# A change to a kernel

A Trainium2 kernel in Tile. Each change is traced through the code before it is run; then its result is given, and at the end why.

## The inputs

From the reference program:

~~~python
D_MODEL = 1024
BATCH = 1
SEQ = 512
DEPTH = 2
ATTN_WIDTH = D_MODEL // 2
RNN_WIDTH = D_MODEL - ATTN_WIDTH
DIFF_HEAD_DIM = 64
N_DIFF_HEADS = ATTN_WIDTH // (2 * DIFF_HEAD_DIM)
V_HEAD_DIM = 2 * DIFF_HEAD_DIM
ROT_DIM = DIFF_HEAD_DIM // 4
ROPE_THETA = 500000.0
LRU_BLOCK = 64
N_LRU_BLOCKS = RNN_WIDTH // LRU_BLOCK
CONV_WIDTH = 4
LRU_C = 8.0
D_FF = 4 * D_MODEL
PLE_DIM = 256
Q_BLOCK = 128
EPS = 1e-6
IN_WIDTH = 3 * ATTN_WIDTH + 2 * RNN_WIDTH
GRID_W = 64
CTX_LEN = 256
N_MIXERS = 3
F32 = jnp.float32
M_EXPAND = 2
M_DI = M_EXPAND * D_MODEL
M_HEADDIM = 64
M_NH = M_DI // M_HEADDIM
M_NG = 8
M_HPG = M_NH // M_NG
M_NS = 128
M_CONV_W = 5
M_CHUNK = 128
M_CONV_CH = M_DI + 2 * M_NG * M_NS
M_IN = M_DI + M_CONV_CH + 2 * M_NH
A_HEADDIM = 64
A_NH = D_MODEL // A_HEADDIM
A_NKV = 4
A_REP = A_NH // A_NKV
A_W = A_NH * A_HEADDIM
A_KW = A_NKV * A_HEADDIM
A_IN = 2 * A_W + 2 * A_KW
A_QBLOCK = 128
ROPE_BASE = 10000.0
S_DI = D_MODEL
S_GROUP = 16
S_NG = S_DI // S_GROUP
def setup_inputs(seed=0):
    out = dict(first_inputs(seed))
    for name, value in second_inputs(seed + 1).items():
        if name != "x":
            out[name + "_2"] = value
    return out
def setup_inputs(seed=0):
    import zlib
    import numpy as np
    out = dict(_drawn_inputs(seed))
    spreads = {}
    factors = {'lam_q': 4.287,
     'b_gate_a': 8.0,
     'b_gate_x': 8.0,
     'g_ple': 7.429,
     'ctx_2': 4.517,
     'norm_w_2': 6.307,
     'final_norm_w_2': 23.142,
     'm_conv_b_2': 7.127,
     'm_d_2': 200.0,
     'm_norm_w_2': 8.0,
     'a_q_norm_2': 8.0,
     'a_k_norm_2': 8.0}
    for name, (base, spread) in spreads.items():
        noise = np.random.default_rng([zlib.crc32(name.encode()), seed]).standard_normal(out[name].shape)
        drawn = base * np.exp(spread * noise) if base else spread * noise
        out[name] = jnp.asarray(drawn.astype(out[name].dtype))
    for name, factor in factors.items():
        out[name] = (out[name] * factor).astype(out[name].dtype)
    return out
~~~

## The kernel

This version passes the check below. Parts that the changes do not touch are left out, as marked.

~~~python
import math
from contextlib import ExitStack
from collections import deque
from itertools import chain, cycle, islice
import numpy as np
import concourse.bacc as bacc
import concourse.bass as bass
import concourse.tile as tile
from concourse import mybir
F32 = mybir.dt.float32
# ... lines 11 to 16 stand in the diff
PSUM = bass.MemoryType.PSUM
DRAM = bass.MemoryType.DRAM
S = 512
D = 1024
KT = D // 128
EPS = 1e-6
NEG = -1e30
TWO_PI_A = 6.28125
TWO_PI_B = 1.93500518798828125e-3
TWO_PI_C = 2 * math.pi - TWO_PI_A - TWO_PI_B
ROUND = 12582912.0
class Weights:
# ... lines 29 to 33 left out
    def _load(self):
        i = self.nload
        kk, mm, srcs = self.specs[i]
        raw = self.pool.tile([128, kk, mm], F32, name="wraw", tag="wraw", bufs=3)
        for m0, src in srcs:
            self.nc.sync.dma_start(raw[:, :, m0:m0 + src.shape[2]], src)
        self.raw[i] = raw
        self.nload += 1
    def _split(self):
        i = self.nsplit
        kk, mm, _ = self.specs[i]
        raw = self.raw.pop(i)
        hi = self.pool.tile([128, kk, mm], F32R, name="whi", tag="whi", bufs=2)
        lo = self.pool.tile([128, kk, mm], F32R, name="wlo", tag="wlo", bufs=2)
        self.nc.scalar.activation(hi, raw, AF.Copy)
        self.nc.gpsimd.tensor_sub(lo, raw, hi)
        self.parts[i] = (hi, lo)
# ... lines 51 to 63 left out
def run(steps):
    for _ in steps:
        pass
def weave(main, side, per):
    due = 0.0
    for _ in main:
# ... lines 70 to 73 left out
def block(w, k0, kk, m0, mm):
    return w[k0 * 128:(k0 + kk) * 128, m0:m0 + mm].rearrange("(k p) m -> p k m", p=128)
class Net:
    def __init__(self, tc, t, ctx):
        self.tc, self.nc, self.t = tc, tc.nc, t
        nc = self.nc
        self.cst = ctx.enter_context(tc.tile_pool(name="cst", bufs=1))
        self.wp = ctx.enter_context(tc.tile_pool(name="wp", bufs=1))
        self.xp = ctx.enter_context(tc.tile_pool(name="xp", bufs=1))
        self.sm = ctx.enter_context(tc.tile_pool(name="sm", bufs=2))
# ... lines 84 to 88 left out
    def bank(self, use):
        i = next(self.uses[use])
        pool, n = (self.psa if 3 < i < 8 else self.psb), 512 if i < 8 else 1024
        return pool.tile([128, n], F32, name="bank%d" % i, tag="bank%d" % i)
# ... lines 93 to 101 left out
    def mmb(self):
        return self.bank("mm")
    def aux(self):
        return self.bank("aux")
    def consts(self):
        nc, t = self.nc, self.t
        idx = self.xp.tile([128, 128], I32, name="idx", tag="sq", bufs=2)
        nc.gpsimd.iota(idx, pattern=[[1, 128]], base=0, channel_multiplier=-1)
        self.ident = self.cst.tile([128, 128], F32, name="ident")
        nc.vector.tensor_scalar(self.ident, idx, 0.0, None, op0=OP.is_equal)
        self.ident_b = self.cst.tile([128, 128], BF16, name="ident_b")
        nc.vector.tensor_copy(self.ident_b, self.ident)
        self.mask = self.cst.tile([128, 128], BF16, name="mask")
        nc.vector.tensor_scalar(self.mask, idx, 0.0, NEG, op0=OP.is_gt, op1=OP.mult)
# ... lines 116 to 119 left out
    def col(self, name, j=0):
        o = self.t["col_at"][name] + j
        return self.cols[:, o:o + 1]
    def rsqrt(self, ss, n, scale):
        v = self.sm.tile([128, n], F32, name="rs_v", tag="rs_v%d" % n)
        self.nc.vector.tensor_scalar(v, ss, scale, EPS, op0=OP.mult, op1=OP.add)
        return self.newton(v, n)
    def newton(self, v, n, pool=None):
        nc = self.nc
        sh = self.sm.tile([128, n], I32, name="rs_s", tag="rs_s%d" % n)
        nc.vector.tensor_scalar(sh, v.bitcast(I32), 1, None, op0=OP.logical_shift_right)
        y = (pool or self.sm).tile([128, n], F32, name="rs_y", tag="rs_y%d" % n)
        nc.vector.tensor_scalar(y.bitcast(I32), sh, -1.0, float(0x5F3759DF), op0=OP.mult, op1=OP.add)
        a = self.sm.tile([128, n], F32, name="rs_a", tag="rs_a%d" % n)
        for i in range(3):
            nc.vector.scalar_tensor_tensor(a, y, -0.5, y, op0=OP.mult, op1=OP.mult)
            nc.vector.tensor_mul(a, a, v)
            nc.vector.scalar_tensor_tensor(y, a, 1.5, y, op0=OP.add, op1=OP.mult)
        return y
    def sums(self, *accs):
        self.accs = [(pool.tile([128, S], F32, name="acc", tag=tag, bufs=1), gain) for pool, tag, gain in accs]
    def square(self, k, h):
        nc = self.nc
        for acc, gain in self.accs:
            sq = self.xp.tile([128, S], F32, name="sq", tag="sq", bufs=2) if k else acc
            self.square_by = nc.scalar.activation(sq, h, AF.Square, scale=self.col(gain, k) if gain else 1.0)
            if k:
                nc.vector.tensor_add(acc, sq, acc)
    def norm(self, h, gain):
        nc = self.nc
        hi, lo = [], []
        for k in range(KT):
            g = self.col(gain, k)
            xh = self.xp.tile([128, S], F32R, name="xh", tag="xh%d" % k)
            xl = self.xp.tile([128, S], F32R, name="xl", tag="xl%d" % k)
            nc.scalar.activation(xh, h[k], AF.Copy, scale=g)
            nc.vector.scalar_tensor_tensor(xl, h[k], g, xh, op0=OP.mult, op1=OP.subtract)
            hi.append(xh)
            lo.append(xl)
        return hi, lo
    def colsums(self, *accs):
        pc, i = self.aux(), 0
        for acc in accs:
# ... lines 163 to 166 left out
    def stats(self, acc, scale, pool=None):
# ... lines 168 to 170 left out
    def spread(self, rc, n, pool=None):
        nc = self.nc
        pb = self.aux()
        dg = self.xp.tile([128, 4, 128], F32, name="dg", tag="sq", bufs=2)
# ... lines 175 to 180 left out
    def mm3(self, out, lh, ll, rh, rl, start, stop):
        mm = self.nc.tensor.matmul
        mm(out, lh, rh, start=start, stop=False)
        mm(out, lh, rl, start=False, stop=False)
        mm(out, ll, rh, start=False, stop=stop)
    def channels(self, hi, lo, kks, evac, nm=2):
# ... lines 187 to 210 left out
    def tokens(self, blocks, evac):
        ps = [self.mmb() for _ in blocks]
        nb = len(blocks)
        for c in range(4):
# ... lines 215 to 217 left out
            for n, (j, i) in enumerate(order):
                hi, lo, b = blocks[i]
# ... lines 220 to 290 left out
        nc.vector.reduce_sum(dots, lq, axis=AX)
# ... lines 292 to 310 left out
    def softplus(self, x, n, sign, pool):
        nc = self.nc
        mk = lambda nm: pool.tile([x.shape[0], n], F32, name="sp_" + nm, tag="sp_%s%d" % (nm, n))
        e, s, s2, p = mk("e"), mk("s"), mk("s2"), mk("p")
# ... lines 315 to 401 left out
        for _ in steps:
# ... lines 403 to 410 left out
        for _, j in order:
            next(parts[j][0], None)
            yield
    def rope_out(self, mp, b, p, rc, parts):
        nc = self.nc
        if b % 2:
            tok = self.xp.tile([128, 8, 64], F32, name="tok", tag="sq", bufs=2)
        else:
            tok = mp.tile([128, 8, 64], F32, name="tok", tag="tok", bufs=2)
# ... lines 420 to 422 left out
        cs = self.cos[:, b, None, :].to_broadcast([128, 8, 8])
# ... lines 424 to 430 left out
        def turn():
            pt = self.aux().rearrange("p (h q) -> p h q", h=4)
# ... lines 433 to 439 left out
    def heads(self, l, mp, qk, v):
# ... lines 441 to 443 left out
        for i in range(len(units) + 3):
# ... lines 445 to 449 left out
            if 0 < i <= len(units):
                hd, b = units[i - 1]
                pe, w = done[hd, b], (b + 1) * 128
                pt = self.aux()
# ... lines 454 to 456 left out
                x = self.ap.tile([128, S], F32, name="pt", tag=("ah%d" if hd % 2 else "al%d") % (4 + b))
# ... lines 458 to 462 left out
            if i > 2 and i % 4 == 2:
                pt = self.aux()
# ... lines 465 to 468 left out
    def scores(self, l, mp, qk, b, sums):
# ... lines 470 to 473 left out
        for c in range(2):
# ... lines 475 to 477 left out
            mm = nc.tensor.matmul
# ... lines 479 to 491 left out
    def values(self, l, mp, hd, pts, v, sums):
        nc = self.nc
        po = self.aux().rearrange("p (b e) -> p b e", b=4)
        es = slice(hd * 128, (hd + 1) * 128)
        for b in range(4):
            for kb in range(b + 1):
                nc.tensor.matmul(po[:, b], pts[b][:, kb * 128:(kb + 1) * 128], v[:, kb, es], start=kb == 0, stop=kb == b)
        r0 = self.sm.tile([128, 4], F32, name="r0")
        nc.vector.reciprocal(r0, sums[:, 0])
        ss = self.sm.tile([128, 4], F32, name="ss")
        sq = mp.tile([128, 128], F32, name="osq", tag="osq", bufs=2)
        for b in range(4):
            nc.scalar.activation(sq, po[:, b], AF.Square, scale=r0[:, b:b + 1], accum_out=ss[:, b:b + 1])
        r = self.rsqrt(ss, 4, 1.0 / 128)
        nc.vector.tensor_mul(r, r, r0)
        on = mp.tile([128, 4, 128], F32, name="on")
        for b in range(4):
            nc.vector.scalar_tensor_tensor(on[:, b], po[:, b], r[:, b:b + 1], self.gsub[:, l],
                                           op0=OP.mult, op1=OP.mult)
        return on
    def split2(self, k, src, eng=None):
# ... lines 513 to 521 left out
    def recur(self, l, mp, xr, hs, gh, gl):
        nc = self.nc
        mk = lambda nm, dt=F32, bufs=1: mp.tile([128, S], dt, name="l" + nm, tag="l" + nm, bufs=bufs)
# ... lines 525 to 543 left out
            a = self.xp.tile([128, S], F32, name="la", tag="acc", bufs=1) if j % 2 else mk("a")
# ... lines 545 to 577 left out
    def mlp(self, l, h):
        nc = self.nc
        xh, xl = self.norm(h, "g_mlp%d" % l)
        _, rb = self.stats(self.accs[0][0], 1.0 / D)
        ctx = ExitStack()
        mp = ctx.enter_context(self.tc.tile_pool(name="mlp%d" % l, bufs=1))
# ... lines 584 to 610 left out
    def ple(self, l, h):
        nc, t = self.nc, self.t
        ctx = ExitStack()
        mp = ctx.enter_context(self.tc.tile_pool(name="ple%d" % l, bufs=1))
# ... lines 615 to 621 left out
        _, rb = self.stats(self.accs[0][0], 1.0 / D)
# ... lines 623 to 644 left out
    def first(self):
# ... lines 646 to 648 left out
        self.banks(mm=(4, 5, 6, 7), sc=(0, 1), aux=(2, 3))
# ... lines 650 to 652 left out
        for k in range(KT):
# ... lines 654 to 657 left out
            h.append(x)
        self.sums((self.xp, "acc", None))
# ... lines 660 to 666 left out
    def mods(self, l, mp):
        nc, t = self.nc, self.t
        c = mp.tile([128, 2, D], F32, name="mc")
        nc.scalar.dma_start(c, t["cond"].partition_broadcast(128))
        th = mp.tile([128, 2, D], F32, name="mth")
        nc.scalar.activation(th, c, AF.Tanh, scale=0.5)
        nc.vector.scalar_tensor_tensor(th, th, 1.0, c, op0=OP.add, op1=OP.mult)
        raw = self.cst.tile([128, 2, 24], F32, name="mraw", tag="mraw")
        mod = self.cst.tile([128, 2, 24], F32, name="mod%d" % l)
        for j in range(24):
            w = mp.tile([128, D], F32, name="mw", tag="mw", bufs=2)
            nc.scalar.dma_start(w, t["mod_wT"][l, j * 128:(j + 1) * 128])
            for v in range(2):
                junk = mp.tile([128, D], F32, name="mj", tag="mj", bufs=1)
                nc.vector.scalar_tensor_tensor(junk, w, 0.5, th[:, v], op0=OP.mult, op1=OP.mult,
                                               accum_out=raw[:, v, j:j + 1])
            if j == 23:
# ... lines 684 to 688 left out
                for v in range(2):
                    nc.vector.scalar_tensor_tensor(gs[:, v], mod[:, v, 8:16], 1.0, self.cols[:, o:o + 8],
                                                   op0=OP.add, op1=OP.mult)
# ... lines 692 to 696 left out
            yield
    def modulate(self, h, n, r, l, v, xh, xl, tmp, tag):
        nc = self.nc
        for k in range(KT):
# ... lines 701 to 703 left out
            nc.scalar.activation(xh[k], u, AF.Identity, bias=sh)
            nc.vector.scalar_tensor_tensor(xl[k], u, sh, xh[k], op0=OP.add, op1=OP.subtract)
    def context(self, l):
        nc, t = self.nc, self.t
        if l == 0:
            self.pool("xc", side="right")
            p = self.pool("ct", side="right")
# ... lines 711 to 715 left out
        acc = p.tile([128, 256], F32, name="acc", tag="acc")
        for k in range(KT):
            sq = p.tile([128, 256], F32, name="sq", tag="sq", bufs=2) if k else acc
            nc.scalar.activation(sq, hc[k], AF.Square)
            if k:
                nc.vector.tensor_add(acc, sq, acc)
        rc, rb = self.stats(acc, 1.0 / D, p)
# ... lines 723 to 725 left out
        if l == 0:
            self.close("ct")
    def latent0(self):
        nc = self.nc
        h = self.h
        acc, ac2 = self.accs[0][0], self.accs[1][0]
        pc = self.colsums(acc, ac2)
        v = self.sm.tile([128, 8], F32, name="v2")
        nc.vector.tensor_scalar(v[:, :4], pc[:, :4], 1.0 / D, EPS, op0=OP.mult, op1=OP.add)
        nc.vector.tensor_scalar(v[:, 4:], v[:, :4], EPS, None, op0=OP.mult)
        nc.vector.scalar_tensor_tensor(v[:, 4:], pc[:, 4:8], 1.0 / D, v[:, 4:], op0=OP.mult, op1=OP.add)
        r = self.r_first = self.newton(v, 8, self.cst)
        rb2 = self.spread(r[:, 4:], 4)
        xh = [self.xp.tile([128, S], F32R, name="xh", tag="xh%d" % k) for k in range(KT)]
        xl = [self.xp.tile([128, S], F32R, name="xl", tag="xl%d" % k) for k in range(KT)]
        self.modulate(h, S, rb2, 0, 0, xh, xl, self.xp, "sq")
        self.xlat = xh, xl
    def second_specs(self):
        t, sp = self.t, []
        w = t["m_in_w"]
        tile_ = lambda w, k0, m0: sp.append((8, 128, [(0, block(w, k0, 8, m0, 128))]))
        dt = block(w, 0, 8, 6144, 64)
        sp.append((8, 128, [(0, dt), (64, dt)]))
# ... lines 749 to 754 left out
        for ms in ((0, 1, 2), (3, 4, 5), (6, 7)):
            for half in range(2):
                for m in ms:
                    tile_(t["m_out_w"], 8 * half, 128 * m)
        w = t["a_in_w"]
        tok = lambda m0: [sp.append((2, 512, [(0, block(w, k0, 2, m0, 512))])) for k0 in (0, 2, 4, 6)]
        gate8 = lambda m0: [tile_(w, 0, 1536 + m) for m in (m0, m0 + 128)]
        gate = lambda m0: [sp.append((4, 256, [(0, block(w, k0, 4, 1536 + m0, 256))])) for k0 in (0, 4)]
        out = lambda k0, kk, mm: [sp.append((kk, mm, [(0, block(t["a_out_w"], k0, kk, m0, mm))])) for m0 in range(0, D, mm)]
        tok(1024), tok(1024), tok(0), tok(512), gate(0), gate(256), gate8(512), gate8(768)
        out(0, 4, 256), out(4, 2, 512), out(6, 1, 1024), out(7, 1, 1024)
        return sp
    def both(self, k0, ev_c, ev_l, parts, ops, last=True):
# ... lines 768 to 770 left out
        if k0 == 0:
            parts[:] = [self.mmb()]
        for k in range(8):
            self.mm3(parts[0][:, :256], wh[:, k], wl[:, k], ch[k], cl[k], k0 + k == 0, last and k == 7)
        if last:
            ev_c(parts[0][:, :256])
        yield
        if k0 == 0:
            parts.append(self.mmb())
        for k in range(8):
            self.mm3(parts[1], wh[:, k], wl[:, k], xh[k], xl[k], k0 + k == 0, last and k == 7)
            if k == 3:
                yield
        if last:
            ev_l(parts[1])
        yield
    def mamba(self):
        nc, t = self.nc, self.t
        self.close("ap", "res")
        self.banks(mm=(4, 5, 6), py=(7,), sc=(0, 1), aux=(2, 3))
        mp = self.pool("mp")
        xh, xl = self.xlat
        ops = (xh, xl, self.xch, self.xcl)
# ... lines 794 to 805 stand in the diff
            u = self.padded(mp)
            o = mp.tile([128, 770], F32, name=tag, tag=tag, bufs=bufs)
            out.append(o)
            def ev_c(p):
                nc.scalar.activation(u[:, 2:258], p, AF.Copy)
            def ev_l(p):
                nc.scalar.activation(u[:, 260:772], p, AF.Copy)
# ... lines 813 to 819 stand in the diff
                def f(p):
                    nc.scalar.activation(th[:, c], p, AF.Tanh, scale=0.5)
                    nc.vector.scalar_tensor_tensor(z[:, c], th[:, c], 1.0, p, op0=OP.add, op1=OP.mult)
                return f
            yield from self.both(0, ev(slice(0, 256)), ev(slice(256, 768)), [], ops)
        x = mp.tile([128, 768], F32, name="dx", tag="xs", bufs=4)
        ev = lambda c: lambda p: nc.scalar.activation(x[:, c], p, AF.Identity, bias=self.col("m_dt_bias"))
        run(self.both(0, ev(slice(0, 256)), ev(slice(256, 768)), [], ops))
        self.steps(mp, x)
        ssd, sz = iter(()), []
        for g in range(8):
            xs, bc = [], []
            slot = [conv(2 * g, "xs", 4, xs), conv(2 * g + 1, "xs", 4, xs), conv(16 + g, "bt", 1, bc), conv(24 + g, "ct", 2, bc)]
            if g:
                slot = [gate(sz), gate(sz)] + slot
            weave(chain(*slot), ssd, self.SSD_STEPS / 18)
            run(ssd)
            sz = []
            ssd = self.ssd(mp, g, bc, xs, sz)
        weave(chain(gate(sz), gate(sz)), ssd, self.SSD_STEPS / 6)
# ... lines 840 to 842 left out
        nc = self.nc
        u = mp.tile([128, 774], F32, name="cu", tag="cu", bufs=2)
        nc.gpsimd.memset(u[:, 0:2], 0.0)
        nc.gpsimd.memset(u[:, 258:260], 0.0)
        nc.gpsimd.memset(u[:, 772:774], 0.0)
        return u
    def conv(self, mp, tile_, u, o):
        nc = self.nc
        a = mp.tile([128, 770], F32, name="ca", tag="ca", bufs=2)
        w = lambda i: self.hcw[:, 32 * i + tile_:32 * i + tile_ + 1]
# ... lines 853 to 865 stand in the diff
        nc.scalar.activation(e, e, AF.Exp)
        q = _log1p_poly()
        nc.vector.tensor_scalar(p, e, q[-1], None, op0=OP.mult)
        for c in q[-2::-1]:
            nc.vector.scalar_tensor_tensor(p, p, c, e, op0=OP.add, op1=OP.mult)
        nc.vector.scalar_tensor_tensor(p, x, 0.0, p, op0=OP.max, op1=OP.add)
        dt = p
        a = tp.tile([128, 1], F32, name="da")
        nc.scalar.activation(a, self.col("m_a_log"), AF.Exp)
        nc.vector.tensor_scalar(a, a, -1.0, None, op0=OP.mult)
        keep = mk("keep").rearrange("p (c s) -> p c s", c=6)
        nc.gpsimd.memset(keep, 1.0)
        nc.gpsimd.memset(keep[:, :, 0:1], 0.0)
        da, la = mk("a"), mk("l")
        nc.vector.tensor_scalar(da, dt, a, None, op0=OP.mult)
        nc.vector.tensor_tensor_scan(la, keep.rearrange("p c s -> p (c s)"), da, 0.0, op0=OP.mult, op1=OP.add)
        tot = tp.tile([128, 6], F32, name="tot")
        c3 = lambda v: v.rearrange("p (c s) -> p c s", c=6)
        nc.vector.tensor_copy(tot, c3(la)[:, :, 127])
        tb = tot[:, :, None].to_broadcast([128, 6, 128])
        for r in (slice(32, 64), slice(96, 128)):
            nc.vector.tensor_sub(da[r], da[r], la[r])
            nc.vector.tensor_add(c3(la)[r], c3(da)[r], tb[r])
        ld = e
        nc.vector.tensor_scalar(ld, dt, 1e-37, None, op0=OP.max)
        nc.scalar.activation(ld, ld, AF.Ln)
# ... lines 892 to 915 stand in the diff
        nc.tensor.matmul(pd[:, :384], self.ones[:64], dg.rearrange("p a b -> p (a b)"), start=True, stop=True)
        self.cdec = mp.tile([128, 6, 64], F32, name="cdec")
        nc.scalar.activation(self.cdec.rearrange("p a b -> p (a b)"), pd[:, :384], AF.Copy)
    def ssd(self, mp, g, bc, xs, sz):
        nc = self.nc
        mm = nc.tensor.matmul
# ... lines 922 to 928 stand in the diff
        xtok = mp.tile([128, 6, 256], F32, name="xtok", tag="xtok")
# ... lines 930 to 935 stand in the diff
                prev[d][b] = a
        wts, yos, pys = {}, {}, {}
        def T_x(c0):
            pt = self.aux()
            for c in range(2):
                for j in range(2):
                    nc.tensor.transpose(pt[:, (2 * c + j) * 128:(2 * c + j + 1) * 128], xs[j][:, tk(c0 + c)], self.ident)
            nc.scalar.activation(flat(xtok[:, c0:c0 + 2]), pt, AF.Copy)
        def T_b(c0, n):
            pt = self.aux()
            for c in range(n):
                nc.tensor.transpose(pt[:, c * 128:(c + 1) * 128], bt[:, tk(c0 + c)], self.ident)
            nc.scalar.activation(flat(btok[:, c0:c0 + n]), pt[:, :n * 128], AF.Copy)
        def CB(c0, n):
            p = self.aux()
# ... lines 951 to 965 stand in the diff
                    tmp = mp.tile([128, 256], F32, name="car", tag="car", bufs=1)
                    f = self.cdec[:, b, 32 * d + 4 * g:32 * d + 4 * g + 4]
# ... lines 968 to 989 stand in the diff
            p = self.aux().rearrange("p (d e) -> p d e", d=2)
            ds = [d for d in range(2) if c in prev[d]]
            for d in ds:
                mm(p[:, d], ct[:, tk(c)], st[:, prev[d][c], d], start=True, stop=True)
            yo = yos[c] = mp.tile([128, 2, 256], F32, name="yo", tag="yo", bufs=2)
            for d in ds:
# ... lines 996 to 1001 stand in the diff
                pys[c0] = self.bank("py").rearrange("p (j s) -> p j s", j=2)
            py, cc = pys[c0], slice((c - c0) * 128, (c - c0) * 128 + 128)
            d0 = 0 if c in prev[0] else 1
            for j in range(2):
                for r in range(2):
                    i = 2 * j + r
                    mm(py[r * 64:(r + 1) * 64, j, cc], xtok[:, c, i * 64:(i + 1) * 64], wts[c][:, i], start=True, stop=False)
                mm(py[:, j, cc], yos[c][:, d0, j * 128:(j + 1) * 128], self.ident, start=False, stop=True)
            if c == c0:
# ... lines 1011 to 1025 stand in the diff
        yield
        T_x(0), T_x(2)
        yield
        T_x(4), T_b(0, 4)
        s0, s1 = S(0), S(1)
        yield
        T_b(4, 2), E(1, 0)
        yield
        s0(), E(1, 1)
        s5 = S(5)
        yield
        s1(), CB(0, 4)
        s4 = S(4)
        yield
        s5(), E(2, 0), W(0)
        s3 = S(3)
        yield
        s4(), E(2, 1), W(1)
        s2 = S(2)
        yield
        s3(), CB(4, 2), W(2)
        yield
        s2(), E(3, 0)
        yield
        E(3, 1), carry(), W(3)
        yield
        O(0), O(1)
        yield
        Y(0), O(2), E(4, 0)
        yield
        Y(1), E(4, 1), W(4)
        yield
        O(3), Y(2)
        yield
        Y(3), O(4)
        yield
        E(5, 0), E(5, 1), O(5), W(5)
        yield
        Y(4)
        yield
        Y(5)
    def mamba_out(self):
        nc, t = self.nc, self.t
        def operands(half, lat, ctx, tg):
            ops = [[pl.tile([128, n], F32R, name="yx", tag=tag % k) for k in range(KT)]
                   for pl, n, tag in ((lat, S, tg + "h%d"), (lat, S, tg + "l%d"), (ctx, 256, "xch%d"), (ctx, 256, "xcl%d"))]
            for k in range(KT):
                y = self.yst.tile([128, 768], F32, name="oy", tag="oy", bufs=2)
                nc.scalar.dma_start(y, self.y_dram[8 * half + k])
                g = self.col("m_norm_w", 8 * half + k)
                for hi, lo, v in ((ops[0][k], ops[1][k], y[:, 256:]), (ops[2][k], ops[3][k], y[:, :256])):
                    nc.scalar.activation(hi, v, AF.Copy, scale=g)
                    nc.vector.scalar_tensor_tensor(lo, v, g, hi, op0=OP.mult, op1=OP.subtract)
            return ops
        first = operands(0, self.xp, self.xc, "x")
        self.close("mp")
        self.banks(mm=(4, 5, 6, 7, 0, 1), aux=(2, 3))
# ... lines 1083 to 1087 left out
        self.sums((self.xp, "acc", None))
        parts = [[] for _ in range(8)]
# ... lines 1090 to 1098 left out
        for k in range(KT):
            nc.vector.scalar_tensor_tensor(h[k], h[k], self.col("g_final", k), rb, op0=OP.mult, op1=OP.mult)
# ... lines 1101 to 1103 left out
        def add(m, v, r, hh, n):
            def f(p):
                u = op.tile([128, S], F32, name="ou", tag="ou", bufs=2)
                nc.vector.tensor_mul(u[:, :n], p, r)
                nc.vector.scalar_tensor_tensor(hh[m], u[:, :n], self.mod[0][:, v, 16 + m:17 + m], hh[m],
                                               op0=OP.mult, op1=OP.add)
# ... lines 1110 to 1112 left out
        for ms in groups:
# ... lines 1114 to 1116 left out
            todo = [self.both(8, add(m, 1, rbc, hc, 256), add(m, 0, rb, h, S), parts[m], second) for m in ms]
# ... lines 1118 to 1124 left out
    def latent1(self):
        h = self.h
        _, rb = self.stats(self.accs[0][0], 1.0 / D)
        xh = [self.xp.tile([128, S], F32R, name="xh", tag="xh%d" % k) for k in range(KT)]
        xl = [self.xp.tile([128, S], F32R, name="xl", tag="xl%d" % k) for k in range(KT)]
        self.modulate(h, S, rb, 1, 0, xh, xl, self.xp, "sq")
        self.xlat = xh, xl
    def attention(self):
        nc, t = self.nc, self.t
        xh, xl = self.xlat
        ap = self.pool("at")
# ... lines 1136 to 1139 left out
        nc.scalar.dma_start(gn, t["qk_norm"].partition_broadcast(128))
        tabs = []
        for i in range(2):
            tb = wk.tile([128, 4, 2, 64], F32, name="tab%d" % i)
            nc.vector.tensor_mul(tb[:, :, 0], tab[:, :, 0], gn[:, i:i + 1, :].to_broadcast([128, 4, 64]))
# ... lines 1145 to 1151 left out
            tabs.append(tb)
# ... lines 1153 to 1156 left out
        def normed(src, nh, b, tb):
            sq = wk.tile([128, 8, 64], F32, name="hsq", tag="hsq", bufs=2)
            x = wk.tile([128, 8, 64], F32, name="hx", tag="hx", bufs=3)
            f = lambda v: v[:, :nh].rearrange("p h d -> p (h d)")
            nc.scalar.activation(f(x), src, AF.Copy)
            nc.scalar.activation(f(sq), src, AF.Square)
            ss = self.sm.tile([128, nh], F32, name="hss", tag="hss%d" % nh)
            nc.vector.reduce_sum(ss, sq[:, :nh], axis=AX)
            r = self.rsqrt(ss, nh, 1.0 / 64)
            o = wk.tile([128, 8, 64], F32, name="ho", tag="ho", bufs=4)
            if tb is None:
                nc.gpsimd.tensor_mul(o[:, :nh], x[:, :nh], gn[:, 1:2, :].to_broadcast([128, nh, 64]))
            else:
                nc.gpsimd.tensor_mul(o[:, :nh], x[:, :nh], tb[:, b, 0:1].to_broadcast([128, nh, 64]))
                sv = tb[:, b, 1].rearrange("p (a f d) -> p a f d", a=2, f=2)
                for a in range(2):
                    for e in range(2):
                        q = lambda v, e: v[:, :nh].rearrange("p h (a f d) -> p h a f d", a=2, f=2)[:, :, a, e]
                        nc.vector.tensor_mul(q(sq, e), q(x, 1 - e),
                                             sv[:, a, e][:, None, :].to_broadcast([128, nh, 16]))
                nc.vector.tensor_add(o[:, :nh], o[:, :nh], sq[:, :nh])
            nc.vector.tensor_mul(o[:, :nh], o[:, :nh], r[:, :, None].to_broadcast([128, nh, 64]))
            return o
        def doubled(o, h0, n):
            d = wk.tile([128, 4, 2, 64], F32, name="hd", tag="hd", bufs=2)
            nc.scalar.activation(d[:, :n], o[:, h0:h0 + n, None, :].to_broadcast([128, n, 2, 64]), AF.Copy)
            pt = self.aux()
            for i in range(n):
                nc.tensor.transpose(pt[:, i * 128:(i + 1) * 128], d[:, i].rearrange("p a d -> p (a d)"), self.ident)
            return pt
        def kv(b, p):
            nc.scalar.activation(vt[:, b], p[:, 256:], AF.Copy)
            o = normed(p[:, :256], 4, b - 2, None if b < 2 else tabs[1])
            def turn():
                src = doubled(o, 0, 4).rearrange("p (h q) -> p h q", h=4)
                s = slice(b * 128, (b + 1) * 128)
                nc.scalar.activation(kh[:, :, s], src, AF.Copy)
                nc.vector.tensor_sub(kl[:, :, s], src, kh[:, :, s])
            self.todo.append(turn)
        def queries(half):
            def ev(b, p):
                o = normed(p, 8, b, tabs[0])
                def turn(i):
                    q, s = qt[2 * half + i], slice(b * 128, (b + 1) * 128)
                    src = doubled(o, 4 * i, 4).rearrange("p (h q) -> p h q", h=4)
                    nc.scalar.activation(q[:, :, s], src, AF.Copy)
                    nc.vector.tensor_sub(q[64:, :, s], src[64:], q[64:, :, s])
# ... lines 1204 to 1206 left out
        def gate_pair(nm):
            def ev(m, p):
                g = ag.tile([128, S], F32, name="ag", tag="ag", bufs=4)
                th = ag.tile([128, S], F32, name="gth", tag="gth", bufs=1)
                nc.scalar.activation(th, p, AF.Tanh, scale=0.5)
# ... lines 1212 to 1220 left out
        self.banks(mm=(0, 1, 2, 3), aux=(6, 7))
# ... lines 1222 to 1236 left out
        self.banks(mm=(4, 5), aux=(6, 7))
# ... lines 1238 to 1242 left out
        self.banks(mm=(4,), sc=(8, 9), aux=(5, 6), py=(7,))
# ... lines 1244 to 1252 left out
        def last_part():
            ps, w = [], {k: self.w.next() for k in (6, 7)}
            def mm(k, i):
                s = slice(i * 128, (i + 1) * 128)
                self.mm3(ps[i], w[k][0][:, 0, s], w[k][1][:, 0, s], *o2[k], k == 6, k == 7)
            for i in range(8):
                ps.append(self.mmb())
                if i < 5:
                    mm(6, i)
            for i in range(8):
                if i > 4:
                    mm(6, i)
                mm(7, i)
                gate, h = self.mod[1][:, 0, 16 + i:17 + i], self.h[i]
                if i in (1, 3, 5):
                    u = wk.tile([128, S], F32, name="ou", tag="ptt", bufs=4)
                    nc.scalar.activation(u, ps[i], AF.Copy, scale=gate)
                    nc.gpsimd.tensor_add(h, u, h)
                else:
                    nc.vector.scalar_tensor_tensor(h, ps[i], gate, h, op0=OP.mult, op1=OP.add)
                self.square(i, h)
        def scores(hd, b):
            kv_ = hd // 4
            sc = self.bank("sc")
            qs = qt[kv_][:, hd % 4, b * 128:(b + 1) * 128]
            for c in (slice(0, 512), slice(512, 768)):
                nc.tensor.matmul(sc[:, c], qs, kh[:, kv_, c], start=True, stop=False)
                nc.tensor.matmul(sc[:, c], qs, kl[:, kv_, c], start=False, stop=True)
            mx = self.sm.tile([128, 1], F32, name="mx1")
            nc.vector.reduce_max(mx, sc[:, :768], axis=AX)
            nc.vector.tensor_scalar(mx, mx, -0.125, None, op0=OP.mult)
            su = self.sm.tile([128, 1], F32, name="su1")
            pe = wk.tile([128, 768], F32, name="pe2", tag="pe2", bufs=3)
            nc.scalar.activation(pe, sc[:, :768], AF.Exp, bias=mx, scale=0.125, accum_out=su)
# ... lines 1287 to 1289 left out
        def turned(pe):
            pt = wk.tile([128, 6, 128], F32, name="ptt", tag="ptt", bufs=4)
            for c0, n in ((0, 4), (4, 2)):
                pp = self.aux()
                for c in range(n):
                    nc.tensor.transpose(pp[:, c * 128:(c + 1) * 128], pe[:, (c0 + c) * 128:(c0 + c + 1) * 128], self.ident)
                dst = pt[:, c0:c0 + n].rearrange("p c q -> p (c q)")
                if n == 4:
                    nc.scalar.activation(dst, pp[:, :n * 128], AF.Copy)
                else:
                    nc.vector.tensor_copy(dst, pp[:, :n * 128])
            return pt
        def attend():
# ... lines 1303 to 1305 left out
            for i in range(len(units) + 2):
# ... lines 1307 to 1311 left out
                if i >= 3 and i % 2:
                    j, b, _ = units[i - 3]
                    if b == 0:
                        po = self.bank("py")
# ... lines 1316 to 1320 left out
                    if b == 3:
# ... lines 1322 to 1324 left out
                        lo = ag.tile([128, S], F32R, name="ol", tag="ol%d" % (j % 4))
                        nc.scalar.activation(hi, u, AF.Copy)
                        nc.vector.tensor_sub(lo, u, hi)
                        o2[j] = (hi, lo)
                yield
# ... lines 1330 to 1341 left out
        self.banks(mm=(4, 0, 1, 2, 3, 5, 6, 7), aux=(5, 6))
        self.sums((self.xp, "acc", None))
        last_part()
        self.close("wk", "at", "ag")
    def finish(self):
        nc, t = self.nc, self.t
        _, rb = self.stats(self.accs[0][0], 1.0 / D)
        with self.tc.issue_after(self.square_by.ins):
            for k in range(KT):
                nc.scalar.activation(self.h[k], self.h[k], AF.Copy, scale=self.col("final_norm", k))
# ... lines 1352 to 1354 left out
def _log1p_poly():
    x = 0.5 + 0.5 * np.cos(np.pi * (np.arange(200) + 0.5) / 200)
    c = np.polynomial.chebyshev.Chebyshev.fit(x, np.log1p(x) / x, 11, domain=[0, 1])
    p = c.convert(kind=np.polynomial.Polynomial, domain=[-1, 1]).coef
# ... lines 1359 to 1372 left out
def columns(parts):
    at, cols, n = {}, [], 0
    for name, v in parts:
        c = np.ascontiguousarray(v.reshape(-1, 128).T)
        at[name] = n
        cols.append(c)
        n += c.shape[1]
    return at, np.ascontiguousarray(np.concatenate(cols, axis=1))
def axial_tables():
    f = np.float32
    pos = np.arange(S)
    inv = f(10000.0) ** (-np.arange(0, 32, 2, dtype=f) / f(32))
    tab = np.zeros((S, 2, 2, 2, 16), f)
    for a, p in enumerate((pos // 64, pos % 64)):
        ang = p.astype(f)[:, None] * inv
        tab[:, 0, a] = np.cos(ang)[:, None]
        tab[:, 1, a, 0], tab[:, 1, a, 1] = -np.sin(ang), np.sin(ang)
    return tab.reshape(4, 128, 2, 64).transpose(1, 0, 2, 3)
def layout(inputs):
    g = {k: np.asarray(v) for k, v in inputs.items()}
    parts = []
    for l in range(2):
        parts += [("g_mix%d" % l, g["g_mix"][l]), ("g_mlp%d" % l, g["g_mlp"][l]), ("g_ple%d" % l, g["g_ple"][l]),
                  ("conv_w%d" % l, g["conv_w"][l]), ("conv_b%d" % l, g["conv_b"][l])]
    for n in ("b_gate_a", "b_gate_x", "lru_lambda"):
        for l in range(2):
            parts.append((n + str(l), g[n][l]))
    parts.append(("g_final", g["g_final"]))
    for l in range(2):
# ... lines 1402 to 1408 stand in the diff
    for i, n in enumerate(("w_gate_a", "w_gate_x")):
        for b in range(8):
            s = slice((b % 2) * 64, (b % 2) * 64 + 64)
            gates[:, i, b // 2, s, s] = g[n][:, b]
    a = {
        "xT": g["x"][0].T, "pT": g["p"][:, 0].transpose(0, 2, 1), "positions": g["positions"].reshape(4, 128).T,
        "cols": cols, "w_gate": gates.reshape(2, 8, 128, 128),
        "lam_q": g["lam_q"].reshape(4, 64), "lam_k": g["lam_k"].reshape(4, 64), "g_subln": g["g_subln"],
# ... lines 1417 to 1422 stand in the diff
    a["qk_norm"] = np.stack([g["a_q_norm_2"][0], g["a_k_norm_2"][0]])
    a["axial"] = axial_tables()
    for n in ("w_in", "w_out", "w_mlp_in", "w_mlp_out", "w_ple_gate", "w_ple_proj"):
        a[n] = g[n]
    return at, {k: np.ascontiguousarray(v) for k, v in a.items()}
def kernel(**inputs):
    from concourse.bass_utils import run_bass_kernel_spmd as run
    at, arrays = layout(inputs)
    nc = bacc.Bacc("TRN2", target_bir_lowering=False, num_devices=1)
    t = {k: nc.dram_tensor(k, v.shape, mybir.dt.from_np(v.dtype), kind="ExternalInput").ap() for k, v in arrays.items()}
    t["col_at"] = at
# ... lines 1434 to 1437 left out
    return np.ascontiguousarray(r.results[0]["out"].T).reshape(1, S, D)
~~~

## The check

Each version is built for the chip and then run in the instruction-level simulator with its race detector on. The run must end, and the outputs must be finite and agree with the reference within bounds. A version can fail by a data race, a semaphore race, a deadlock, NaN or inf, wrong values, a read of memory that it has not written, or a refusal by the build. The simulator fills memory that was never written with NaN and refuses most reads of bytes that still belong to an earlier tile. Tile gives a tile its slot at its first write; tiles of one tag take their slots in the order in which the code first writes them, while other ready work may be reordered; a deadlock over slots is found when the kernel is built.

## Change 1, to the kernel above

~~~diff
--- before.py
+++ after.py
@@ -11,6 +11,7 @@
 F32R = mybir.dt.float32r
 BF16 = mybir.dt.bfloat16
 I32 = mybir.dt.int32
+U8 = mybir.dt.uint8
 AF = mybir.ActivationFunctionType
 OP = mybir.AluOpType
 AX = mybir.AxisListType.X
@@ -794,12 +795,20 @@
         o = t["col_at"]["m_conv_w"]
         self.hcw = mp.tile([128, 192], F32, name="hcw")
         nc.vector.tensor_scalar(self.hcw, self.cols[:, o:o + 192], 0.5, None, op0=OP.mult)
-        self.sel = mp.tile([128, 64], F32R, name="sel")
-        nc.vector.tensor_add(self.sel, self.ident[:, :64], self.ident[:, 64:])
-        self.mask2 = mp.tile([128, 128], BF16, name="mask2")
+        sel = mp.tile([128, 16], F32, name="sel")
+        half = mp.tile([128, 16], F32, name="half")
+        for out, k0 in ((sel, 0), (half, 64)):
+            nc.vector.reduce_sum(out, self.ident[:, k0:k0 + 64].rearrange("p (g r) -> p g r", r=4), axis=AX)
+        self.sel = mp.tile([128, 16], F32R, name="self")
+        nc.vector.tensor_add(self.sel, sel, half)
+        self.rth = mp.tile([128, 4], F32, name="rth")
+        nc.vector.reduce_sum(self.rth, self.ident.rearrange("p (g r) -> p r g", r=4), axis=AX)
+        self.before = mp.tile([128, 128], U8, name="before")
         idx = self.xp.tile([128, 128], I32, name="idx2", tag="sq", bufs=2)
         nc.gpsimd.iota(idx, pattern=[[1, 128]], base=0, channel_multiplier=-1)
-        nc.vector.tensor_scalar(self.mask2, idx, 0.0, NEG, op0=OP.is_lt, op1=OP.mult)
+        nc.vector.tensor_scalar(self.before, idx, 0.0, None, op0=OP.is_lt)
+        self.skip = mp.tile([128, 32], F32, name="skip")
+        nc.scalar.dma_start(self.skip, t["m_d"].partition_broadcast(128))
         self.y_dram = self.dr.tile([16, 128, 768], F32, name="y_dram")
         self.yacc = self.yst.tile([128, 768], F32, name="yacc")
         def conv(tile_, tag, bufs, out):
@@ -813,7 +822,7 @@
                 self.conv(mp, tile_, u, o)
             yield from self.both(0, ev_c, ev_l, [], ops)
         def gate(out):
-            th = mp.tile([128, 768], F32, name="zt", tag="zt")
+            th = mp.tile([128, 770], F32, name="zt", tag="zt")[:, :768]
             z = mp.tile([128, 768], F32, name="z", tag="z", bufs=2)
             out.append(z)
             def ev(c):
@@ -853,13 +862,13 @@
         nc.scalar.activation(a, u[:, 2:772], AF.Identity, scale=w(2), bias=w(5))
         for i in (0, 1, 3, 4):
             nc.vector.scalar_tensor_tensor(a, u[:, i:i + 770], w(i), a, op0=OP.mult, op1=OP.add)
-        th = mp.tile([128, 770], F32, name="cth", tag="cth", bufs=1)
+        th = mp.tile([128, 770], F32, name="cth", tag="zt", bufs=1)
         nc.scalar.activation(th, a, AF.Tanh)
         nc.vector.scalar_tensor_tensor(o, th, 1.0, a, op0=OP.add, op1=OP.mult)
     def steps(self, mp, x):
         nc, t = self.nc, self.t
         tp = mp
-        slots = {"e": ("xs", 4), "p": ("xs", 4), "l": ("xs", 4), "keep": ("z", 2), "a": ("z", 2), "pk": ("zt", 1)}
+        slots = {"e": ("xs", 4), "p": ("xs", 4), "l": ("xs", 4), "keep": ("z", 2), "a": ("z", 2), "pk": ("zt", 1), "qd": ("ct", 2)}
         mk = lambda nm: mp.tile([128, 768], F32, name="d" + nm, tag=slots[nm][0], bufs=slots[nm][1])
         e, p = mk("e"), mk("p")
         nc.vector.scalar_tensor_tensor(e, x, -1.0, x, op0=OP.mult, op1=OP.min)
@@ -892,24 +901,30 @@
         nq = x
         nc.vector.tensor_sub(nq, ld, la)
         lo = slice(64, 128)
-        self.rows = []
-        for nm, v in (("R", la), ("Q", nq)):
-            o = mp.tile([128, 768], F32R, name="row" + nm)
-            nc.scalar.activation(o, v, AF.Copy)
-            nc.vector.tensor_sub(o[lo], v[lo], o[lo])
-            self.rows.append(o)
+        rows = mp.tile([128, 768], F32R, name="rows", tag="bt")
+        nc.scalar.activation(rows, la, AF.Copy)
+        nc.vector.tensor_sub(rows[lo], la[lo], rows[lo])
+        self.sums4 = mp.tile([128, 6, 4, 128], F32R, name="sums4")
+        for c in range(6):
+            nc.vector.tensor_mul(self.sums4[:, c], rows[:, None, c * 128:(c + 1) * 128].to_broadcast([128, 4, 128]),
+                                 self.rth[:, :, None].to_broadcast([128, 4, 128]))
+        qd = mk("qd")
+        nc.vector.tensor_copy(qd[:64], nq[:64])
+        nc.vector.tensor_copy(qd[lo], dt[lo])
         pk = mk("pk")
         nc.scalar.activation(pk[:64], la[:64], AF.Exp)
         nc.vector.tensor_add(c3(da)[lo], c3(nq)[lo], tb[lo])
         nc.scalar.activation(pk[lo], da[lo], AF.Exp)
         self.tok = mp.tile([128, 6, 128], F32, name="tokf")
-        for c0, n in ((0, 4), (4, 2)):
-            pt = self.aux()
-            for c in range(n):
-                nc.tensor.transpose(pt[:, c * 128:(c + 1) * 128], pk[:, (c0 + c) * 128:(c0 + c + 1) * 128], self.ident)
-            nc.scalar.activation(self.tok[:, c0:c0 + n].rearrange("p c s -> p (c s)"), pt[:, :n * 128], AF.Copy)
+        self.tokq = mp.tile([128, 6, 128], F32, name="tokq")
+        for dst, src in ((self.tokq, qd), (self.tok, pk)):
+            for c0, n in ((0, 4), (4, 2)):
+                pt = self.aux()
+                for c in range(n):
+                    nc.tensor.transpose(pt[:, c * 128:(c + 1) * 128], src[:, (c0 + c) * 128:(c0 + c + 1) * 128], self.ident)
+                nc.scalar.activation(dst[:, c0:c0 + n].rearrange("p c s -> p (c s)"), pt[:, :n * 128], AF.Copy)
         nc.scalar.activation(tot, tot, AF.Exp)
-        dg = tp.tile([64, 6, 64], F32, name="dgc")
+        dg = self.xp.tile([64, 6, 64], F32, name="dgc", tag="sq", bufs=2)
         nc.vector.tensor_mul(dg, self.ident[:64, None, :64].to_broadcast([64, 6, 64]),
                              tot[:64, :, None].to_broadcast([64, 6, 64]))
         pd = self.aux()
@@ -922,7 +937,6 @@
         bt, ct = bc
         at = [0, 128, 258, 386, 514, 642]
         tk = lambda c: slice(at[c], at[c] + 128)
-        rowR, rowQ = self.rows
         r4 = lambda v: v.rearrange("p (r d) -> p r d", r=4)
         flat = lambda v: v.rearrange("p c s -> p (c s)")
         btok = mp.tile([128, 6, 128], F32, name="btok", tag="btok")
@@ -930,6 +944,7 @@
         cb = mp.tile([128, 6, 128], F32, name="cb", tag="cb")
         st = mp.tile([128, 6, 2, 256], F32, name="st", tag="st")
         factor = lambda c, o, d: self.tok[:, c, o + 32 * d + 4 * g:o + 32 * d + 4 * g + 4][:, :, None].to_broadcast([128, 4, 64])
+        direct = mp.tile([128, 6, 4], F32, name="direct")
         prev = [{}, {}]
         for d, order in ((0, (0, 1, 2, 3, 4, 5)), (1, (1, 0, 5, 4, 3, 2))):
             for a, b in zip(order, order[1:]):
@@ -951,15 +966,26 @@
             for c in range(n):
                 mm(p[:, c * 128:(c + 1) * 128], bt[:, tk(c0 + c)], ct[:, tk(c0 + c)], start=True, stop=True)
             nc.scalar.activation(flat(cb[:, c0:c0 + n]), p[:, :n * 128], AF.Copy)
+            cs = slice(c0, c0 + n)
+            dd = self.sm.tile([128, 6], F32, name="dd")
+            for c in range(c0, c0 + n):
+                junk = self.xp.tile([128, 128], F32, name="dj", tag="sq", bufs=2)
+                nc.vector.scalar_tensor_tensor(junk, cb[:, c], 1.0, self.ident, op0=OP.mult, op1=OP.mult,
+                                               accum_out=dd[:, c:c + 1])
+            nc.vector.tensor_mul(direct[:, cs], self.tokq[:, cs, 96 + 4 * g:100 + 4 * g],
+                                 dd[:, cs, None].to_broadcast([128, n, 4]))
+            nc.vector.tensor_add(direct[:, cs], direct[:, cs],
+                                 self.skip[:, None, 4 * g:4 * g + 4].to_broadcast([128, n, 4]))
         def S(c):
+            ds = [d for d in range(2) if c in prev[d].values()]
             xw = mp.tile([128, 2, 256], F32, name="xw", tag="xw", bufs=2)
-            for d in range(2):
+            for d in ds:
                 nc.gpsimd.tensor_mul(r4(xw[:, d]), r4(xtok[:, c]), factor(c, 64, d))
-            return lambda: S_mm(c, xw)
-        def S_mm(c, xw):
+            return lambda: S_mm(c, xw[:, ds[0]:ds[-1] + 1], st[:, c, ds[0]:ds[-1] + 1], 256 * len(ds))
+        def S_mm(c, xw, to, n):
             p = self.aux()
-            mm(p, btok[:, c], flat(xw), start=True, stop=True)
-            nc.scalar.activation(flat(st[:, c]), p, AF.Copy)
+            mm(p[:, :n], btok[:, c], flat(xw), start=True, stop=True)
+            nc.scalar.activation(flat(to), p[:, :n], AF.Copy)
         def carry():
             for d, order in ((1, (1, 0, 5, 4, 3)), (0, (0, 1, 2, 3, 4))):
                 for a, b in zip(order, order[1:]):
@@ -968,22 +994,18 @@
                     nc.vector.tensor_mul(r4(tmp), r4(st[:, a, d]), f[:, :, None].to_broadcast([128, 4, 64]))
                     nc.vector.tensor_add(st[:, b, d], st[:, b, d], tmp)
         def E(c, d):
-            ck = slice(c * 128, (c + 1) * 128)
             pe = self.bank("sc")
-            h0 = 32 * d + 4 * g
-            mm(pe, rowQ[:, ck], self.sel[:, h0:h0 + 4, None].to_broadcast([128, 4, 128]), start=True, stop=False)
+            i = 8 * d + g
+            mm(pe, self.sel[:, i:i + 1].to_broadcast([128, 128]), flat(self.sums4[:, c]), start=True, stop=True)
+            if d == 0:
+                e = wts[c] = mp.tile([128, 4, 128], F32, name="wt", tag="wt", bufs=4)
+            else:
+                e = self.xp.tile([128, 4, 128], F32, name="ee", tag="acc", bufs=1)
             for r in range(4):
-                mm(pe[:, r * 128:(r + 1) * 128], self.sel[:, h0 + r:h0 + r + 1].to_broadcast([128, 128]),
-                   rowR[:, ck], start=False, stop=False)
-            m = self.mask2 if d == 0 else self.mask
-            mm(pe, self.ident_b, m[:, None, :].to_broadcast([128, 4, 128]), start=False, stop=True)
-            if d == 0:
-                wts[c] = mp.tile([128, 4, 128], F32, name="wt", tag="wt", bufs=4)
-                nc.scalar.activation(flat(wts[c]), pe, AF.Exp)
-            else:
-                e = mp.tile([128, 512], F32, name="ee", tag="ee", bufs=1)
-                nc.scalar.activation(e, pe, AF.Exp)
-                nc.vector.tensor_add(flat(wts[c]), flat(wts[c]), e)
+                h = 32 * d + 4 * g + r
+                nc.scalar.activation(e[:, r], pe[:, r * 128:(r + 1) * 128], AF.Exp, bias=self.tokq[:, c, h:h + 1])
+            if d == 1:
+                nc.vector.copy_predicated(wts[c], self.before[:, None, :].to_broadcast([128, 4, 128]), e)
         def W(c):
             nc.vector.tensor_mul(wts[c], wts[c], cb[:, c, None, :].to_broadcast([128, 4, 128]))
         def O(c):
@@ -996,6 +1018,9 @@
                 nc.vector.tensor_mul(r4(yo[:, d]), r4(p[:, d]), factor(c, 0, d))
             if len(ds) == 2:
                 nc.gpsimd.tensor_add(yo[:, 0], yo[:, 0], yo[:, 1])
+            own = mp.tile([128, 256], F32, name="own")
+            nc.gpsimd.tensor_mul(r4(own), r4(xtok[:, c]), direct[:, c, :, None].to_broadcast([128, 4, 64]))
+            nc.gpsimd.tensor_add(yo[:, ds[0]], yo[:, ds[0]], own)
         def Y(c):
             c0 = c - c % 2
             if c == c0:
@@ -1011,15 +1036,13 @@
                 return
             for j in range(2):
                 y = mp.tile([128, 256], F32, name="y", tag="y", bufs=2)
-                nc.vector.scalar_tensor_tensor(y, xs[j][:, at[c0]:at[c0] + 256], self.col("m_d", 2 * g + j), py[:, j],
-                                               op0=OP.mult, op1=OP.add)
                 tt = slice(c0 * 128, c0 * 128 + 256)
-                nc.vector.scalar_tensor_tensor(y, y, 0.5, sz[j][:, tt], op0=OP.mult, op1=OP.mult)
+                nc.vector.scalar_tensor_tensor(y, py[:, j], 0.5, sz[j][:, tt], op0=OP.mult, op1=OP.mult)
                 nc.scalar.dma_start(self.y_dram[2 * g + j, :, tt], y)
                 if g == 0 and j == 0:
                     nc.scalar.activation(self.yacc[:, tt], y, AF.Square)
                 else:
-                    sq = mp.tile([128, 256], F32, name="ysq", tag="ysq", bufs=2)
+                    sq = self.xp.tile([128, 256], F32, name="ysq", tag="sq", bufs=2)
                     nc.scalar.activation(sq, y, AF.Square)
                     nc.gpsimd.tensor_add(self.yacc[:, tt], sq, self.yacc[:, tt])
         E(0, 0), E(0, 1)
@@ -1402,7 +1425,7 @@
         parts += [("norm_w%d" % l, g["norm_w_2"][l]), ("mod_b%d" % l, g["mod_b_2"][l])]
     twice = lambda v: np.concatenate([v.reshape(-1), v.reshape(-1)])
     parts += [("final_norm", g["final_norm_w_2"]), ("m_conv_w", g["m_conv_w_2"][0]), ("m_conv_b", g["m_conv_b_2"][0]),
-              ("m_norm_w", g["m_norm_w_2"][0]), ("m_d", np.repeat(g["m_d_2"][0], 64)),
+              ("m_norm_w", g["m_norm_w_2"][0]),
               ("m_dt_bias", twice(g["m_dt_bias_2"][0])), ("m_a_log", twice(g["m_a_log_2"][0]))]
     at, cols = columns(parts)
     gates = np.zeros((2, 2, 4, 128, 128), np.float32)
@@ -1417,6 +1440,7 @@
     }
     for n in ("m_in_w", "m_out_w", "a_in_w", "a_out_w"):
         a[n] = g[n + "_2"][0]
+    a["m_d"] = g["m_d_2"][0]
     a["cT"] = g["ctx_2"][0].T
     a["cond"] = np.stack([g["c_2"][0], g["c_ctx_2"]])
     a["mod_wT"] = g["mod_w_2"].transpose(0, 2, 1)
~~~

### Trace

1. The diff, in order.
   - `U8` is added.
   - `sel` becomes a [128,16] F32R tile built from two reduces. `rth` [128,4], `before` U8 [128,128] and `skip` [128,32] (DMA) are new, and `mask2` goes.
   - The gate's `th` becomes 770 wide and sliced. The conv's `cth` moves to tag `zt`.
   - `steps`: two row tiles become one `rows` on tag `bt`, `sums4` [128,6,4,128] F32R, `qd` on tag `ct`, and a second transposed tile `tokq`. `dgc` moves to xp tag `sq`.
   - `ssd`: `direct`, `dd` and `dj` (xp `sq`) are new. `S` handles only needed directions. `E` is one matmul, four Exps and a `copy_predicated`, with `ee` on xp `acc`. `O` adds `own`. `Y` drops the D term, and `ysq` moves to xp `sq`.
   - Layout: `m_d` leaves `cols` and becomes its own array.

2. Selector algebra. `sel` reduces ident columns 0..63 in groups of 4, `half` columns 64..127, and their sum gives `sel[p,i]=1` when (p mod 64)//4 = i. `rth[p,r]=1` when p mod 4 = r. `E` uses `i = 8 * d + g`, hence heads 32d+4g..+3. For g=0,d=0 the group is rows 0..3 and 64..67. For g=3,d=1, i=11 gives rows 44..47 and 108..111, and 32+12=44 agrees. For g=7,d=1, i=15 gives rows 60..63 and 124..127. `sums4[p,c,r,s]=rows*rth` leaves, for slot r, one hi row and one lo row. `rows[:64]` is rounded `la` and `rows[lo]` is `la[lo]-rows[lo]`, the remainder; the duplicated dt weights make both halves the same heads. The product is hi+lo of `la` at every output partition. Multiplying by 0 or 1 adds no rounding.

3. Is the Q half of the exponent still there? `bias=self.tokq[:, c, h:h + 1]` with h<64. `qd[:64]` is `nq`, transposed so that tokens lie on partitions. The partition index is the source token, as it was when `rowQ` was stationary. The exponent is la[t]+nq[s], as before, without the mask. The bias is a [128,1] F32 column, which the ScalarE page of the Trainium skill allows as a per-partition pointer operand.

4. The mask. Old d=0 masked idx<0 (column < partition) and d=1 masked idx>0, so both contributed on the diagonal. Now d=0 fills everything and `copy_predicated` puts d=1 where `before` (idx<0) is 1. The diagonal keeps d=0 only. Is the d=1 diagonal lost? There la−la+ln dt leaves weight dt·cb[s,s]. `CB` forms `dd` as the diagonal of `cb` through ident and `accum_out`, then multiplies by `tokq[..., 96+4g:100+4g]`, which is `dt[lo]` rows 96+4g, i.e. direction 1 heads 4g..4g+3. The missing term is restored, and `skip` adds D for the same heads.

5. Where the direct term lands. `own = xtok * direct` per head is token-major; it is added to `yo[:, ds[0]]`. `Y` reads `d0 = 0 if c in prev[0] else 1`. c=0: prev[0] has keys 1..5, prev[1] keys 0,5,4,3,2, so ds=[1], d0=1. c=1: ds=[0], d0=0. c=3: ds=[0,1], d0=0. These agree. The old D term used `xs[j]` at the same tokens; xtok is its transpose, and head order 4g+2j+half matches `np.repeat(...,64)`. The outer 0.5 still applies to the sum.

6. `CB(4,2)`: cs=4..6, dd columns 4 and 5 written before being read; columns 0..3 of that tile are unread. `CB(0,4)` precedes `O(0)`; `CB(4,2)` precedes `O(4)`. All of `direct` is therefore written in time.

7. `S` with fewer directions. `prev[0].values()` is 0..4, `prev[1].values()` is 1,0,5,4,3. c=2 gives ds=[0], c=5 gives [1], the rest both. For c=5, xw[:,1:2] is written and read, n=256, and st[:,5,1:2] is filled. Unfilled are st[2,1] and st[5,0]. Could anything read them? `carry` touches d1 at 1,0,5,4,3 and d0 at 0..4; `O` reads `prev[d][c]`, always a value. No NaN is reached.

8. Tags. `zt`: a gate's `th` lives over its two evacuations, across yields; could a conv's `cth` come between and need the one slot? `chain(*slot)` runs gates whole before convs, and `ssd` uses no `zt`, so the single slot is free each time. `pk` is consumed by the transposes in `steps`. `rows` on `bt` ends at `sums4`, before g=0's conv to `bt`. `qd` on `ct` ends at its transposes. `acc`: the previous holder is read last in `latent0`; `ee` is consumed at once by `copy_predicated`. A new `acc` starts in `mamba_out`. xp `sq`: `idx2`, `dgc` (1536 B in a 2048 B slot), `dj` and `ysq` are each finished within a few lines, so two slots suffice in code order.

9. Slots with one buffer: `own` is written and read by gpsimd only, each Q7 core on its own partitions, and Tile tracks it. `direct` of g+1 waits for readers from g, which `run(ssd)` puts earlier in code. No cycle appears.

10. Operands. `reduce_sum` goes to F32, not F32R. `before` is a 1-byte SBUF write; PSUM's 4-byte rule does not touch it. gpsimd reads only SBUF. `E`'s matmul writes 512 fp32, one bank, as a closed group, so the earlier three-part accumulation leaves no stale start flag. `scalar_tensor_tensor(y, py...)` has one PSUM input. `skip` is DMA'd in full from `t["m_d"]`, 32 values, declared by the loop over `arrays`. `copy_predicated` operands all start at partition 0, so the quadrant rule holds; its argument order reads destination, mask, data.

11. Space per partition. Out: two rows 6144, `cth` 3080, `ee` 2048, `ysq` 2048, `dgc` 1536, old sel and `mask2` 512, together 15368. In: `sums4` 12288, `tokq` 3072, `own` 1024, small ones about 500, together near 16900. Growth is about 1.5 KiB; the total cannot be formed from the printed lines.

12. Overflow. Without the mask, d=0 at t<s has exponent la[t]−la[s]+ln dt, which can be positive and may pass 88 over a 128-token chunk. Does an inf survive? In `wts` those positions (column<partition) are exactly the ones `before` replaces; in `ee` the large side is column>partition, which is not copied. `W` multiplies only after the replacement, so no inf·0 is formed. Kept entries have decaying exponents. An inf may stand briefly in SBUF; only a check on intermediates would object, and the stated condition concerns outputs.

13. Forecast: the algebra, tags and first writes close. The riskiest new access is the unmasked Exp into `wts`, closed by `copy_predicated(wts[c], self.before...)` ahead of `W`. Remaining doubt lies in transient inf and in the unseen space total. A pass is expected.

Verdict before the run: it passes the check (chance of passing: 73 in 100).

### Result

The version produced NaN or inf.

~~~text
NonfiniteError: dt.float32@bank0_10960_set:[[512, 128], [1, 128]]_acted has 7384 nonfinite elements, 45.068359375%
~~~

## Trying a fix

Step 12 names it: `bank0` holds `pe`, the [128,128] pattern is one head's Exp, and 7384 nonfinite elements fit within the 8128 unmasked ones. Both directions need the biased exponent bounded before Exp; clamping there keeps the single matmul and the predicated copy.

~~~diff
--- before.py
+++ after.py
@@ -1004,5 +1004,7 @@
             for r in range(4):
                 h = 32 * d + 4 * g + r
-                nc.scalar.activation(e[:, r], pe[:, r * 128:(r + 1) * 128], AF.Exp, bias=self.tokq[:, c, h:h + 1])
+                nc.vector.tensor_scalar(e[:, r], pe[:, r * 128:(r + 1) * 128], self.tokq[:, c, h:h + 1], 80.0,
+                                        op0=OP.add, op1=OP.min)
+            nc.scalar.activation(flat(e), flat(e), AF.Exp)
             if d == 1:
                 nc.vector.copy_predicated(wts[c], self.before[:, None, :].to_broadcast([128, 4, 128]), e)
~~~

Kept entries have exponents no larger than ln dt, far below 80, so the clamp alters only entries that `before` discards, and exp(80) is finite in fp32. No tile is added and each first write keeps its place in code order. The risks are `tensor_scalar` with one pointer scalar and one immediate, and a later fault in `copy_predicated` or the direct term that this stop hid. A pass is more likely than not. Chance of passing: 80 in 100.

The patched version passed the check.

The pass confirms that the clamp stops the nonfinite Exp result, together with a `tensor_scalar` that takes one pointer scalar and one immediate; the patched version was not run on a chip. The patch cures the fault, since no overflowing exponent reaches Exp in either direction. It gives up the bias inside Exp: four biased Exps become four vector instructions and one Exp. The single matmul and `copy_predicated` stay. No other printed place needs it.

## Why change 1 failed

The check lists NaN or inf as a failure of its own, and the message shows that this covers what an activation produces, even where a later line overwrites it. Before the change, the mask matmul in `E` added `NEG` to the discarded side in `pe` before Exp ran.

On a chip, the code overwrites the d=0 infinities before `W` and does not copy d=1's, so only the checker would likely object (not run).

The trace in hindsight. Step 12 found the exact place and then dismissed it: "only a check on intermediates would object, and the stated condition concerns outputs". That limit was assumed: the check names NaN or inf beside its condition on the outputs. The size was left at "may pass 88", although the printed code gives `la` as a running sum over 128 tokens, restarted by `keep`. Step 4 treated the loss of the mask only as a question of which direction wins, not of what Exp sees. Step 13 again closes the unmasked Exp by a line that runs after it. The patched version leaves the selector algebra of step 2 and, but for the clamp, the exponent of step 3 as they were and passes, so those two hold.

To carry over. When a mask added before an exponential is replaced by a selection after it, bound the exponent over the discarded region too wherever it can overflow: this checker rejects an inf produced by the activation even if a later line overwrites it.
